# A change to a kernel

A Trainium2 kernel in raw Bass. Each change is traced through the code before it is run; then its result is given, and at the end why.

## The inputs

From the reference program:

~~~python
D_MODEL = 1024
BATCH = 1
SEQ = 256
DEPTH = 1
HEAD_DIM = D_MODEL // 16
GLA_HEADS = 4
GLA_DK = HEAD_DIM // 2
GLA_DV = HEAD_DIM
GLA_GATE_RANK = 16
GLA_GATE_TAU = 16.0
GLA_CHUNK = 64
CONV_CH = 4 * HEAD_DIM
CONV_GROUPS = 4
CONV_WIDTH = 31
DIFF_HEADS = 4
DIFF_D = HEAD_DIM
Q_BLOCK = 128
D_MIX = GLA_HEADS * GLA_DV + CONV_CH + DIFF_HEADS * 2 * DIFF_D
IN_SPLITS = (GLA_HEADS * GLA_DK, GLA_HEADS * GLA_DK, GLA_HEADS * GLA_DV, GLA_GATE_RANK,
             GLA_HEADS * GLA_DV, 2 * CONV_CH, DIFF_HEADS * 2 * DIFF_D,
             DIFF_HEADS * 2 * DIFF_D, DIFF_HEADS * 2 * DIFF_D)
N_IN = sum(IN_SPLITS)
N_GROUPS = 4
EXPERTS_PER_GROUP = 4
N_EXPERTS = N_GROUPS * EXPERTS_PER_GROUP
TOP_K = 2
D_EXPERT = D_MODEL // 4
EPS = 1e-6
DEPTH_2 = 2
HEAD_DIM_2 = D_MODEL // 16
NSA_HEADS = 8
NSA_KV_GROUPS = 2
FOX_HEADS = 4
MOBA_HEADS = 4
MIX_WIDTH = (NSA_HEADS + FOX_HEADS + MOBA_HEADS) * HEAD_DIM_2
ROPE_DIM = HEAD_DIM_2 // 4
ROPE_THETA = 500000.0
CMP_LEN = 32
def setup_inputs(seed=0):
    out = dict(first_inputs(seed))
    for name, value in second_inputs(seed + 1).items():
        if name != "x":
            out[name + "_2"] = value
    return out
def setup_inputs(seed=0):
    import zlib
    import numpy as np
    out = dict(_drawn_inputs(seed))
    spreads = {}
    factors = {'gla_norm_g': 5.258,
     'conv_norm_g': 5.446,
     'conv_norm_b': 8.0,
     'diff_qnorm_g': 2.752,
     'diff_knorm_g': 2.942,
     'diff_lq2': 8.0,
     'diff_subln_g': 2.906,
     'router_group_b': 6.696,
     'router_expert_b': 7.85,
     'norm_g_2': 3.64,
     'b_ada_2': 6.119,
     'fox_fbias_2': 64.0,
     'cmp_pos_2': 7.072}
    for name, (base, spread) in spreads.items():
        noise = np.random.default_rng([zlib.crc32(name.encode()), seed]).standard_normal(out[name].shape)
        drawn = base * np.exp(spread * noise) if base else spread * noise
        out[name] = __import__('jax').numpy.asarray(drawn.astype(out[name].dtype))
    for name, factor in factors.items():
        out[name] = (out[name] * factor).astype(out[name].dtype)
    return out
~~~

## The kernel

This version passes the check below. Parts that the changes do not touch are left out, as marked.

~~~python
from contextlib import ExitStack
import numpy as np
import concourse.bass as bass
from concourse import mybir
ALU = mybir.AluOpType
ACT = mybir.ActivationFunctionType
F32 = mybir.dt.float32
F32R = mybir.dt.float32r
I32 = mybir.dt.int32
X = mybir.AxisListType.X
# ... lines 11 to 18 stand in the diff
ROWS = [("glang", 64), ("cng", 256), ("cnb", 256), ("qn", 64), ("kn", 64), ("lq1", 64), ("lk1", 64),
        ("lq2", 64), ("lk2", 64), ("subg", 128), ("rb", 20), ("foxb", 8), ("inv", 8)]
def offsets(table):
# ... lines 22 to 28 left out
class Tok:
    def __init__(self, eng, sem=None, value=None):
        self.eng, self.sem, self.value, self.used = eng, sem, value, False
class Queues:
    def __init__(self, nc, sems):
        self.nc, self.sems = nc, sems
        self.q = {e: [] for e in sems}
# ... lines 36 to 42 stand in the diff
        def add(w):
            if w is None:
                return
            if isinstance(w, Tok):
                w.used = True
                flat.append(w)
            else:
                for v in w:
                    add(v)
        add(waits)
        if eng in self.bar:
            flat.append(self.bar.pop(eng))
# ... lines 55 to 61 stand in the diff
        flat = []
        def add(w):
            if w is None:
                return
            if isinstance(w, Tok):
                w.used = True
                flat.append(w)
            else:
                for v in w:
                    add(v)
        add(waits)
        n = self.dma_count.get(id(sem), 0) + 16
        self.dma_count[id(sem)] = n
        tok = Tok("dma", sem, n)
        self.q[eng].append((lambda e: fn(e).then_inc(sem, 16), flat, None))
        return tok
    def number(self):
        for eng, items in self.q.items():
            n = 0
            for _, _, tok in items:
                if tok is not None and tok.used:
                    n += 1
                    tok.sem, tok.value = self.sems[eng], n
    def run(self, eng, e):
        seen = {}
        for fn, waits, tok in self.q[eng]:
# ... lines 88 to 98 left out
class Build:
    def __init__(self, nc, io, order, dry, stage, dbg):
        self.nc, self.io, self.order, self.dry = nc, io, order, dry
        self.stage, self.dbg = stage, dbg
        self.asked = []
    def pe(self, fn, w=()):
        return self.Q.put("pe", fn, w)
    def dve(self, fn, w=(), chain=True):
        return self.Q.put("dve", fn, w, chain)
    def act(self, fn, w=(), chain=True):
        return self.Q.put("act", fn, w, chain)
    def pool(self, fn, w=(), chain=True):
# ... lines 111 to 116 stand in the diff
        return self.dve(lambda e: e.tensor_scalar(out, a, s1, s2, op0, op1), w, chain)
    def cp(self, out, a, w=(), chain=True):
        return self.dve(lambda e: e.tensor_copy(out, a), w, chain)
    def acopy(self, out, a, w=(), chain=True, scale=1.0):
        return self.act(lambda e: e.activation(out, a, ACT.Copy, scale=scale), w, chain)
    def af(self, out, a, f, w=(), chain=True, **kw):
        return self.act(lambda e: e.activation(out, a, f, **kw), w, chain)
    def mm(self, out, lhsT, rhs, start, stop, w=()):
        return self.pe(lambda e: e.matmul(out, lhsT, rhs, start=start, stop=stop), w)
    def tr(self, out, in_, w=()):
        ident = self.ident[0:in_.shape[0], 0:in_.shape[0]]
        return self.pe(lambda e: e.transpose(out, in_, ident), [w, self.cw])
    def debug(self, name, ap, w):
        if name in self.dbg and not self.dry:
            t = self.Q.dma("sp", lambda e: e.dma_start(self.dbg[name], ap), self.s_out, w)
            self.Q.bar = {e: t for e in ("pe", "dve", "act", "pool")}
    def load(self, n):
        key, width = self.order[n]
        slot = n % NRAW
        raw = self.raw[:, slot, 0:width]
        src = self.io["wu"][n, :, 0:width]
        self.loaded.append(self.Q.dma("sp", lambda e: e.dma_start(raw, src), self.s_raw[slot],
                                      self.rawfree[slot]))
        self.rawfree[slot] = None
    def split(self, n):
        key, width = self.order[n]
        slot, m = n % NRAW, self.nsplit % NSPL
        self.nsplit += 1
        raw = self.raw[:, slot, 0:width]
        hi, lo = self.whi[:, m, 0:width], self.wlo[:, m, 0:width]
        th = self.acopy(hi, raw, [self.loaded[n], self.splfree[m]], chain=False)
        tl = self.tt(lo, raw, hi.bitcast(F32), ALU.subtract, [self.loaded[n], th, self.splfree[m]], chain=False)
        self.rawfree[slot] = [th, tl]
        self.splfree[m] = None
        self.ready[n] = (m, th, tl)
    def take(self, key, width=UW, split=True):
        n = self.nunit
        self.nunit += 1
        self.asked.append((key, width))
        if self.dry:
            self.order.append((key, width))
            self.order_split[n] = split
        assert self.order[n] == (key, width)
        total = n + 1 if self.dry else len(self.order)
        self.ahead(n)
        return n
# ... lines 163 to 180 left out
    def give(self, n, tok):
        if self.order_split[n]:
            self.splfree[self.ready[n][0]] = tok
        else:
            self.rawfree[n % NRAW] = tok
    def lin_rows(self, bank, hT, kts, n, kt0, off, width, step, t, first, last, w=()):
# ... lines 187 to 189 left out
        for i, kt in enumerate(kts):
            wh = self.whi[:, m, off + i * step:off + i * step + width]
            wl = self.wlo[:, m, off + i * step:off + i * step + width]
            xh, xl = hi[:, kt, t * 128:t * 128 + 128], lo[:, kt, t * 128:t * 128 + 128]
            f = first and i == 0
            la = last and i == len(kts) - 1
            self.mm(bank, xh, wh, f, False, [w, th] if i == 0 else ())
            self.mm(bank, xl, wh, False, False)
            tok = self.mm(bank, xh, wl, False, la, [tl] if i == 0 else ())
        return tok
    def up(self, name, j, hT, hw, first):
        n1 = self.take((name, "a", j))
# ... lines 202 to 206 left out
        def tile(n, f, bank, w):
            m, th, tl = self.ready[n]
            for kt in range(8):
                c = kt * 256 + f * 128
                wh, wl = self.whi[:, m, c:c + 128], self.wlo[:, m, c:c + 128]
                self.mm(bank, wh, hi[:, kt, :], kt == 0, False, [w, th] if kt == 0 else ())
                self.mm(bank, wh, lo[:, kt, :], False, False)
                tok = self.mm(bank, wl, hi[:, kt, :], False, kt == 7, [tl] if kt == 0 else ())
# ... lines 215 to 219 left out
        self.give(n1, ta[1])
        n2 = self.take((name, "b", j))
# ... lines 222 to 229 stand in the diff
        return ta, tb
    def hidden(self, f, ta, tb, hi, lo, free, gate=None, gw=None):
# ... lines 232 to 234 left out
        t1 = self.af(s, self.ps[:, 4 + f, 0:256], ACT.Silu, [ta, self.silfree[r]], chain=False)
        self.bfree[4 + f] = t1
        late = self.modlate if f == 1 else None
        if gate is not None:
            t0 = self.tt(p, self.ps[:, 6 + f, 0:256], gate, ALU.mult, [tb, gw, self.silfree[r]], chain=False)
            self.bfree[6 + f] = [t0, late]
            t2 = self.tt(p, p, s, ALU.mult, [t1, t0], chain=False)
        else:
            t2 = self.tt(p, self.ps[:, 6 + f, 0:256], s, ALU.mult, [tb, t1, self.silfree[r]], chain=False)
            self.bfree[6 + f] = [t2, late]
        t3 = self.acopy(hi, p, [t2, free], chain=False)
        t4 = self.tt(lo, p, hi.bitcast(F32), ALU.subtract, [t3, free], chain=False)
        self.silfree[r] = [t3, t4]
        return [t3, t4]
    def rstd(self, out, ss, n, w):
        m = ss.shape[-1]
        t = self.ts(out, ss, 1.0 / n, ALU.mult, EPS, ALU.add, w)
        return self.pool(lambda e: e.tensor_tensor(out, out, self.mhalf[:, 0:m], ALU.pow), [t, self.cw])
    def norm_T(self, g, shift, gw):
        toks = []
        tn = []
        for t in range(2):
            tk = self.af(self.xn[:, t, :], self.x[:, t, :], ACT.Square, [self.xw, self.xnfree],
                         accum_out=self.st[:, t:t + 1])
            tn.append(tk)
        r = self.rstd(self.st[:, 2:4], self.st[:, 0:2], D, tn)
        for t in range(2):
            toks.append(self.ts(self.xn[:, t, :], self.x[:, t, :], self.st[:, 2 + t:3 + t], ALU.mult, w=[r]))
        last = None
        es = []
        for kp in range(4):
            b = kp
            for k in range(2):
                kt = 2 * kp + k
                for t in range(2):
                    o = self.ps[:, b, k * 256 + t * 128:k * 256 + t * 128 + 128]
                    tk = self.tr(o, self.xn[:, t, kt * 128:kt * 128 + 128], [toks[t], self.bfree[b]])
            for k in range(2):
                kt = 2 * kp + k
                src = self.ps[:, b, k * 256:k * 256 + 256]
                if shift is None:
                    e = self.ts(self.hT[:, kt, :], src, g[:, kt:kt + 1], ALU.mult, w=[tk, gw, self.mixfree], chain=False)
                else:
                    e = self.ts(self.hT[:, kt, :], src, g[:, kt:kt + 1], ALU.mult, shift[:, kt:kt + 1], ALU.add,
# ... lines 279 to 293 left out
    def T4(self, dst, srcs, w, free=None, b=7, scale=None, eng="dve"):
# ... lines 295 to 297 left out
        src = self.ps[0:srcs[0].shape[-1], b, 0:n * 128]
# ... lines 299 to 306 left out
    def attention(self, heads, vd, scale, w, emit, extra=None):
        G = 2
        n = len(heads)
        st = {}
        def scores(g):
            r = g % 2
            toks = []
            for i in range(G):
                qT, kT, V = heads[g * G + i]
                b = 2 * r + i
                bank = self.ps[:, b, :]
                m = [(bank[:, 0:128], qT[:, 0:128], kT[:, 0:128], 0, 0, 128),
                     (bank[:, 128:384], qT[:, 128:256], kT[:, 0:256], 1, 0, 256)]
                for (o, q_, k_, qt, k0, kn) in m:
                    first = self.mm(o, q_, k_, True, extra is None, [w, self.bfree[b]])
# ... lines 322 to 325 left out
            S = self.asb[:, r, :, :]
            ps2 = self.ps[:, 2 * r:2 * r + 2, 0:384]
            mask = self.mask[:, :].unsqueeze(1).to_broadcast([128, 2, 384])
# ... lines 329 to 335 left out
            t2 = self.dve(lambda e: e.tensor_reduce(mx[:, 1, :], S[:, :, 128:384], X, ALU.max), [ta], chain=False)
# ... lines 337 to 339 left out
            for i in range(G):
                for t in range(2):
                    a, z = (0, 128) if t == 0 else (128, 384)
                    te.append(self.af(P[:, i, a:z], S[:, i, a:z], ACT.Exp, [t3, self.apfree[r], self.arfree[r]], chain=False,
                                      scale=scale, bias=self.anm[:, r, t, i:i + 1],
# ... lines 345 to 349 left out
            st[g] = (te, tr)
        def values(g):
            r = g % 2
            te, tr = st[g]
# ... lines 354 to 387 left out
        scores(0)
        for g in range(n // G):
# ... lines 390 to 395 stand in the diff
        for kp in range(4):
            b = kp
            for k in range(2):
                kt = 2 * kp + k
                for t in range(2):
                    o = self.ps[:, b, k * 256 + t * 128:k * 256 + t * 128 + 128]
                    last = self.tr(o, src[:, t, kt * 128:kt * 128 + 128], [w, self.bfree[b]])
            dst = self.xnT[:, 2 * kp:2 * kp + 2, :].rearrange("p a b -> p (a b)")
            e = self.cp(dst, self.ps[:, b, :], [last, self.hfree], chain=False)
# ... lines 405 to 414 left out
    def proj_cb(self, name, ncols, hT, hw, evac):
        for c in range(0, ncols, 512):
            width = min(512, ncols - c)
            bt = [None, None]
            for half in range(2):
                n = self.take((name, c, half), 4 * width)
                for t in range(2):
                    b = (2 * (c // 512) + t) % 4
                    bt[t] = self.lin_rows(self.ps[:, b, 0:width], hT, range(4 * half, 4 * half + 4), n, 0, 0, width,
                                          width, t, half == 0, half == 1, [hw, self.bfree[b]] if half == 0 else [hw])
                self.give(n, bt[1])
# ... lines 426 to 434 stand in the diff
        t = self.dve(lambda e: e.tensor_reduce(st, sq, X, ALU.add), chain=True)
        r = self.rstd(st, st, gs, [t])
        return self.tt(y, y, st.unsqueeze(2).to_broadcast([128, ng, gs]), ALU.mult, [r])
    def negabs(self, out, a, w):
        return self.dve(lambda e: e.scalar_tensor_tensor(out, a, -1.0, a, ALU.mult, ALU.min), w, True)
    def log_sigmoid(self, z, a, w):
        self.negabs(a, z, w)
        t = self.Q.last["dve"]
        self.af(a, a, ACT.Exp, [t])
        t = self.af(a, a, ACT.Ln, bias=1.0)
        self.ts(z, z, 0.0, ALU.min)
        return self.tt(z, z, a, ALU.subtract, [t])
    def first_mixer(self):
        pj = self.pj1
        cw = self.cw
        hs = self.norm_T(self.col("mixg"), None, cw)
        pw = []
        def evac(c, t, bank, width, tk):
            if t == 0:
                e = self.acopy(pj[:, t, c:c + width], bank, [tk], chain=False)
            else:
# ... lines 456 to 464 stand in the diff
        qk = sc(0, [128, 2, 256])
        bb = sc(2, [128, 256])
# ... lines 467 to 472 left out
        st = self.att(4, [128, 2, 3, 128])
        glr = self.att(8, [16, 256])
        tq = self.T4(qk[:, 0, :], [pj[:, 0, 0:128], pj[:, 1, 0:128]], [pw, last], scale=float(32 ** -0.5), b=4)
# ... lines 476 to 478 left out
        t = self.mm(z, self.col("glaw")[0:16, :], glr, True, True, [tg, cw, self.bfree[7]])
        t = self.ts(aa, z, self.col("glab"), ALU.add, w=[t, cw])
        self.bfree[7] = t
        t = self.log_sigmoid(aa, bb, [t])
        t = self.ts(aa, aa, 1.0 / 16.0, ALU.mult)
        t = self.dve(lambda e: e.tensor_tensor_scan(bb, self.ones[:, 0:256], aa, 0.0, ALU.mult, ALU.add), [t], True)
        lv = []
        for li, s in enumerate([128, 64, 32, 16, 8, 4, 2, 1]):
# ... lines 487 to 489 left out
            lv.append(self.tt(dv, bv, bv[:, :, s - 1:s].to_broadcast([128, nb, 2 * s]), ALU.subtract, [t], chain=False))
        t = self.negabs(ke[:, :, :], ke[:, :, :], lv)
        t = self.af(ke[:, :, :], ke[:, :, :], ACT.Exp, [t])
        t1 = self.tt(qe, ke, qk[:, 0, :].unsqueeze(1).to_broadcast([128, 8, 256]), ALU.mult, [t, tq])
        t2 = self.tt(ke, ke, qk[:, 1, :].unsqueeze(1).to_broadcast([128, 8, 256]), ALU.mult, [t, t1, tk_])
        ob = self.ps[:, 6, :].rearrange("p (a b) -> p a b", b=64)
        stf = [None, None]
        mkf = None
        for h in range(4):
# ... lines 499 to 501 left out
            t = self.mm(b01, ke[P, 0, 0:128], qe[P, 0, 128:256], True, True, [t1, t2, self.bfree[4 + r]])
            e1 = self.acopy(st[:, r, 1, :], b01, [t, stf[r]], chain=False)
            self.bfree[4 + r] = e1
            ev = [e1]
            for blk in range(2):
                B = slice(128 * blk, 128 * blk + 128)
                for l in range(8):
                    bank = 2 * blk + l // 4
                    oo = self.ps[:, bank, (l % 4) * 128:(l % 4) * 128 + 128]
# ... lines 511 to 514 left out
                    t = self.mm(oo, a_, b_, True, True, [self.bfree[bank], t1, t2])
                e2 = self.tt(mk, self.ps[:, 2 * blk:2 * blk + 2, :].rearrange("p a (b c) -> p (a b) c", c=128),
                             self.gmask, ALU.mult, [t, cw])
                self.bfree[2 * blk] = self.bfree[2 * blk + 1] = e2
                ms = mk.rearrange("p l i -> p i l")
                dst = st[:, r, 2 * blk, :]
                ev.append(self.dve(lambda e, dst=dst, ms=ms: e.tensor_reduce(dst, ms, X, ALU.add), [stf[r]], True))
            v = [pj[:, t_, 256 + 64 * h:320 + 64 * h] for t_ in range(2)]
# ... lines 523 to 528 stand in the diff
        t = self.tt(o, o, self.row("glang").unsqueeze(1).to_broadcast([128, 8, 64]), ALU.mult, [cw])
        tz = self.af(osq, pj[:, :, 528:784], ACT.Silu, [t])
        for t_ in range(2):
# ... lines 532 to 535 left out
        dg = sc(9, [128, 4, 128])
# ... lines 537 to 539 left out
        t = self.af(z, pj[:, :, 1040:1296], ACT.Sigmoid, [t, mg])
# ... lines 541 to 546 left out
        dgf = [None] * 4
        n = 0
        for ct in range(2):
# ... lines 550 to 560 stand in the diff
            for ct in range(2):
                t = self.tr(self.ps[:, 2, (2 * t_ + ct) * 128:(2 * t_ + ct) * 128 + 128],
                            yf[:, ct, 128 * t_:128 * t_ + 128], [e, self.bfree[2]])
        bk = self.ps[:, 2, :].rearrange("p (a b) -> p a b", b=64)
        mu = self.st[:, 24:32]
# ... lines 566 to 568 left out
        self.ts(mu, mu, 1.0 / 64, ALU.mult)
        self.tt(y, y, mu.unsqueeze(2).to_broadcast([128, 8, 64]), ALU.subtract)
        self.group_norm(y, 8, 64, ysq, self.st[:, 16:24], [])
        y2 = y.rearrange("p (t c) d -> p t (c d)", t=2)
        self.tt(y2, y2, self.row("cng").unsqueeze(1).to_broadcast([128, 2, 256]), ALU.mult)
        t = self.tt(y2, y2, self.row("cnb").unsqueeze(1).to_broadcast([128, 2, 256]), ALU.add)
        m2 = self.af(self.mix[:, :, 256:512], y2, ACT.Silu, [t])
        lam = self.st[:, 32:36]
        l4 = self.row("lq1")[:, 0:64]
        lw = sc(15, [128, 2, 64])
        self.tt(lw[:, 0, :], self.row("lq1"), self.row("lk1"), ALU.mult, [cw])
        self.tt(lw[:, 1, :], self.row("lq2"), self.row("lk2"), ALU.mult)
        t = self.dve(lambda e: e.tensor_reduce(lam[:, 0:2], lw, X, ALU.add), [], True)
        t = self.af(lam[:, 0:2], lam[:, 0:2], ACT.Exp, [t])
        t = self.tt(lam[:, 2:3], lam[:, 1:2], lam[:, 0:1], ALU.subtract, [t])
        lamt = self.ts(lam[:, 3:4], lam[:, 2:3], -0.2, ALU.add)
        q = pj[:, :, 1296:2320]
        q4 = pj[:, :, 1296:2320].rearrange("p t (g d) -> p t g d", d=64)
        dsq = sc(16, [128, 2, 16, 64])
        ss = self.st2[:, 0:32].rearrange("p (t g) -> p t g", t=2)
        t = self.tt(dsq, q4, q4, ALU.mult, [m2, dgf])
        t = self.dve(lambda e: e.tensor_reduce(ss, dsq, X, ALU.add), [], True)
        r = self.rstd(self.st2[:, 0:32], self.st2[:, 0:32], 64, [t])
        for t_ in range(2):
            self.tt(q4[:, t_], q4[:, t_], ss[:, t_].unsqueeze(2).to_broadcast([128, 16, 64]), ALU.mult, [r])
            self.tt(q4[:, t_, 0:8], q4[:, t_, 0:8], self.row("qn").unsqueeze(1).to_broadcast([128, 8, 64]), ALU.mult)
            t = self.tt(q4[:, t_, 8:16], q4[:, t_, 8:16], self.row("kn").unsqueeze(1).to_broadcast([128, 8, 64]), ALU.mult)
        QK = sc(0, [128, 4, 2, 256])
        qw = []
        for h in range(4):
            c = 128 * h
            qw.append(self.T4(QK[:, h].rearrange("p a b -> p (a b)"), [q[:, 0, c:c + 128], q[:, 1, c:c + 128],
                      q[:, 0, 512 + c:640 + c], q[:, 1, 512 + c:640 + c]], [t], b=4 + h, eng="act" if h % 2 else "dve"))
# ... lines 602 to 607 left out
        def emit(i, t_, o_, ri, w):
            return self.ts(DO[:, t_, i, :], o_, ri, ALU.mult, w=w, chain=False)
# ... lines 610 to 618 left out
        self.group_norm(od, 8, 128, odq, self.st[:, 16:24], [t])
        self.ts(od, od, 0.8, ALU.mult)
        for t_ in range(2):
            m3 = self.tt(self.mix[:, t_, 512:1024].rearrange("p (h d) -> p h d", d=128), od[:, 4 * t_:4 * t_ + 4, :],
                         self.row("subg").unsqueeze(1).to_broadcast([128, 4, 128]), ALU.mult)
# ... lines 624 to 627 left out
        def evac2(c, t, bank, width, tk):
            e = self.tt(self.x[:, t, c:c + width], bank, self.x[:, t, c:c + width], ALU.add, [tk])
# ... lines 630 to 643 left out
    def moe(self):
        cw = self.cw
# ... lines 646 to 694 left out
        for p in range(8):
# ... lines 696 to 699 left out
            dst = gb[:, 2 * p:2 * p + 2, :].rearrange("p a b -> p (a b)")
# ... lines 701 to 708 left out
        def down(e_, hid):
# ... lines 710 to 724 left out
            self.give(n, tk)
# ... lines 726 to 728 left out
        for e_ in range(16):
# ... lines 730 to 734 left out
            self.fill()
            if prev is not None:
                down(e_ - 1, prev)
                self.fill()
            prev = hid
        self.hfree = tb[1]
        tk = down(15, prev)
        self.flush()
# ... lines 743 to 749 left out
                self.xw.append(e)
        self.hidfree = [tk, self.xw]
# ... lines 752 to 781 stand in the diff
            return None
        l, j, n = done[0][0], done[0][1], 2 * len(done)
        t = self.tt(self.mod2[:, 72 * l + 2 * j:72 * l + 2 * j + n], self.ps[:, bank, 256:256 + n],
                    self.col("bada")[:, 72 * l + 2 * j:72 * l + 2 * j + n], ALU.add, [w, self.cw], chain=False)
# ... lines 786 to 801 stand in the diff
        ng = self.col("ng2")[:, 24 * l:24 * l + 24].rearrange("p (i k) -> p i k", i=3)
        self.modw = self.dve(lambda e: e.scalar_tensor_tensor(m4[:, :, 1, :], m4[:, :, 1, :], 1.0, ng, ALU.add, ALU.mult),
                             [self.modt[l], self.cw], True)
    def gate_rows(self, i):
# ... lines 806 to 808 left out
        for c in range(2):
            for k in range(4):
                dgt = self.dgt[:, k, :]
                col = m4[:, i, 2, 4 * c + k:4 * c + k + 1]
                d = self.ts(dgt, self.ident, col, ALU.mult, f, ALU.mult, w=[self.modw, self.dgtf[k]], chain=False)
                self.dgtf[k] = tk = self.mm(self.ps[:, 4 + c, 128 * k:128 * k + 128], self.ones[:, 0:128], dgt, True, True,
# ... lines 815 to 819 left out
    def gated_add(self, i, t_, c, bank, tk):
        tmp = self.xn[:, t_, c:c + 512]
        a = self.tt(tmp, bank, self.gbc[:, c:c + 512], ALU.mult, [tk, self.gw, self.xnfree], chain=False)
# ... lines 823 to 827 left out
    def ffn(self, l, i):
# ... lines 829 to 831 left out
        for j in range(11):
            ta, tb = self.up(("ffn", l, i), j, (self.hhi, self.hlo), hs, False)
# ... lines 834 to 836 left out
            self.fill()
        self.hfree = tb[1]
        self.flush()
        self.gate_rows(2 * i)
        for j in range(11):
            n = self.take(("w2", l, i, j))
            m, th, tl = self.ready[n]
            for t_ in range(2):
                for c in range(2):
                    b = 2 * t_ + c
                    for k in range(2):
# ... lines 848 to 853 left out
                        self.mm(self.ps[:, b, :], hi, wh, s, False, [hid[ft], th, tl, self.bfree[b] if s else None])
                        self.mm(self.ps[:, b, :], lo, wh, False, False)
# ... lines 856 to 863 stand in the diff
            for c in range(2):
                self.bfree[2 * t_ + c] = self.gated_add(2 * i, t_, 512 * c, self.ps[:, 2 * t_ + c, :], tk)
        self.xnfree = None
        self.debug("xf%d%d" % (l, i), self.x[:, :, :], self.xw)
    def rope_tables(self):
        f = self.rsc
        pos, ang, k, r = f(0, [128, 2]), f(2, [128, 2, 8]), f(18, [128, 2, 8]), f(34, [128, 2, 8])
        self.cp(pos, self.posi, [self.cw])
        for t_ in range(2):
            self.ts(ang[:, t_, :], self.row("inv"), pos[:, t_:t_ + 1], ALU.mult)
        two_pi = 2 * np.pi
        c1 = 6.28125
        c2 = float(np.float32(int((two_pi - c1) * 2 ** 20) / 2 ** 20))
        c3 = float(np.float32(two_pi - c1 - c2))
        magic = 12582912.0
        for out, quarter, add in ((self.sinT, 0.0, 0.0), (self.cosT, 0.25, float(np.pi / 2))):
            self.ts(k, ang, float(1 / two_pi), ALU.mult, quarter, ALU.add)
            self.ts(k, k, magic, ALU.add)
            self.ts(k, k, magic, ALU.subtract)
# ... lines 883 to 885 left out
            self.ts(r, r, add, ALU.add)
            t = self.ts(r, r, 3.1415925, ALU.min, -3.1415925, ALU.max)
            t = self.af(out, r, ACT.Sin, [t])
# ... lines 889 to 891 left out
    def rope(self, lo, nh, w):
# ... lines 893 to 896 left out
        c = self.cosT.unsqueeze(2).to_broadcast(sh)
        s = self.sinT.unsqueeze(2).to_broadcast(sh)
        a, b, d, e = [self.rsc(64 + 160 * i, [128, 2, nh, 8]) for i in range(4)]
        self.tt(a, r1, c, ALU.mult, [w, self.ropew])
        self.tt(b, r2, s, ALU.mult, chain=False)
        self.tt(d, r1, s, ALU.mult, chain=False)
        self.tt(e, r2, c, ALU.mult, chain=False)
        t = self.tt(r1, a, b, ALU.subtract)
        return self.tt(r2, e, d, ALU.add)
    def mixer(self, l):
        pj = self.pj2
        cw = self.cw
# ... lines 909 to 927 left out
        A = sc(10, [128, 2, 16, 30])
# ... lines 929 to 935 left out
        for t_ in range(2):
            src = pj[:, t_, 0:512].rearrange("p (g h d) -> p h g d", g=2, d=64)
            wq.append(self.cp(QR[:, t_], src, [w0, self.mixfree], chain=False))
            src = pj[:, t_, 512:768].rearrange("p (j d) -> p j d", d=64).unsqueeze(2).to_broadcast([128, 4, 2, 64])
# ... lines 940 to 952 left out
        for kv in range(2):
# ... lines 954 to 958 left out
            src = self.ps[:, 4 + kv, :].rearrange("p (g t) -> p g t", g=2)
# ... lines 960 to 978 left out
        for kv in range(2):
            b = 4 + kv
            for half in range(2):
                n = self.take(("cw1", l, kv, half))
                m, wh_, wl_ = self.ready[n]
                for k in range(8):
                    kt = 8 * half + k
# ... lines 986 to 1057 left out
        for br, kc, vc in ((1, 0, 896), (2, 1, 1152)):
# ... lines 1059 to 1064 left out
            def emit(i, t_, o_, ri, w, br=br):
                c = cf[:, t_, i:i + 1]
                a = self.tt(c, ri, sg4[:, t_, i, br:br + 1], ALU.mult, [w[1], tsg, mixc], chain=False)
                dst = self.mix[:, t_, 64 * i:64 * i + 64]
# ... lines 1069 to 1081 left out
        src = self.ps[0:1, 4:6, :].rearrange("p a (b c) -> p (a b) c", c=256)
# ... lines 1083 to 1088 left out
        for base, dst in ((1304, QF), (2076, QM)):
# ... lines 1090 to 1142 left out
    def build(self):
        nc, io = self.nc, self.io
        with ExitStack() as ctx:
            def sb(name, shape, dt=F32):
                return ctx.enter_context(nc.sbuf_tensor(name, shape, dt))
            self.ps = ctx.enter_context(nc.psum_tensor("ps", [128, 8, 512], F32))[:, :, :]
            self.raw = sb("raw", [128, NRAW, UW])[:, :, :]
            self.whi = sb("whi", [128, NSPL, UW], F32R)[:, :, :]
            self.wlo = sb("wlo", [128, NSPL, UW], F32R)[:, :, :]
            self.x = sb("x", [128, 2, D])[:, :, :]
            def over(name, shape):
                at = (nc.sbuf_base + 31) // 32 * 32
                base = sb(name, shape)
# ... lines 1156 to 1175 left out
            self.mix = sb("mix", [128, 2, D])[:, :, :]
            mixf = self.mix.rearrange("p a b -> p (a b)")
            self.hT = mixf.rearrange("p (a b) -> p a b", b=256)
            self.sil = mixf[:, 0:1024].rearrange("p (a b) -> p a b", b=256)
            self.prd = mixf[:, 1024:2048].rearrange("p (a b) -> p a b", b=256)
# ... lines 1181 to 1187 stand in the diff
            cst = sb("cst", [128, NCST])
            def c_(name):
                a, n = CSOFF[name]
                return cst[:, a:a + n]
            self.ident, self.ones, self.mask = c_("ident"), c_("ones"), c_("mask")
            self.triu = c_("triu").rearrange("p (a b) -> p a b", a=2)
            self.mhalf, self.iom4 = c_("mhalf"), c_("iom4")
            self.cmask = c_("cmask").rearrange("p (a b) -> p a b", a=2)
            gf = greg[:, :]
            self.gmask = gf[:, 0:1024].rearrange("p (a b) -> p a b", b=128)
            self.sel16 = gf[0:16, 1024:3072].rearrange("p (a b) -> p a b", b=128)
            self.rw = sb("rw", [128, 8, 20])[:, :, :]
# ... lines 1200 to 1203 left out
            self.posi = sb("posi", [128, 2], I32)[:, :]
            self.st = sb("st", [128, 72])[:, :]
            self.st2 = sb("st2", [128, 48])[:, :]
            self.cosT = sb("cosT", [128, 2, 8])[:, :, :]
            self.sinT = sb("sinT", [128, 2, 8])[:, :, :]
            rs = sb("rs", [128, 1088])
            self.dgt = rs[:, 512:1024].rearrange("p (a b) -> p a b", b=128)
            an = sb("an", [128, 40])
# ... lines 1212 to 1216 left out
            def view(base, at, shape):
                n = int(np.prod(shape[1:]))
# ... lines 1219 to 1229 left out
            self.ahi = areg[:, 0:960].rearrange("p (a b c) -> p a b c", a=2, b=16)
            self.alo = areg[:, 960:1920].rearrange("p (a b c) -> p a b c", a=2, b=16)
# ... lines 1232 to 1237 stand in the diff
            self.nunit = self.nload = self.nahead = self.nsplit = 0
            self.upn = self.hr = 0
            self.loaded, self.ready = [], {}
            self.rawfree = [[] for _ in range(NRAW)]
            self.splfree = [[] for _ in range(NSPL)]
# ... lines 1243 to 1249 left out
            ld = lambda i, dst, src: self.Q.dma("act", lambda e: e.dma_start(dst, src), self.s_c[i])
            xt = [ld(0, self.x, io["x"].rearrange("b (t p) d -> p (b t) d", p=128))]
            self.xw = xt
# ... lines 1253 to 1261 stand in the diff
            self.Q.number()
            block = ctx.enter_context(nc.Block())
            Q = self.Q
            n_out = Q.dma_count.get(id(self.s_out), 0)
            @block.sync
            def _(e):
                Q.run("sp", e)
                e.wait_ge(self.s_out, n_out)
            @block.scalar
            def _(e):
                Q.run("act", e)
            @block.vector
            def _(e):
                Q.run("dve", e)
            @block.gpsimd
            def _(e):
                Q.run("pool", e)
            @block.tensor
            def _(e):
                Q.run("pe", e)
    def run_stages(self):
# ... lines 1283 to 1286 left out
        if s >= 3:
            self.rope_tables()
# ... lines 1289 to 1297 stand in the diff
                    self.ffn(l, 1)
                if s < 5:
                    break
        self.final()
CONSTS = [("ident", 128), ("ones", 256), ("mask", 384), ("triu", 512), ("mhalf", 32), ("iom4", 8), ("cmask", 30)]
CSOFF, NCST = offsets(CONSTS)
def constants():
    f = np.float32
    c = np.zeros((128, NCST), f)
    p = np.arange(128)
    def put(name, a):
        at, n = CSOFF[name]
        c[:, at:at + n] = np.asarray(a, f).reshape(128, n)
    put("ident", np.eye(128))
    put("ones", np.ones((128, 256)))
    k = np.arange(256)
    put("mask", np.concatenate([np.where(k[None, :128] <= p[:, None], 0, NEG),
                                np.where(k[None, :] <= 128 + p[:, None], 0, NEG)], 1))
    put("triu", np.stack([(128 * t + p[:, None] <= k[None, :]) for t in range(2)], 1))
    put("mhalf", np.full((128, 32), -0.5))
    put("iom4", np.tile(np.arange(4) - 4, (128, 2)))
    ce = np.arange(15) * 16 + 31
    put("cmask", np.stack([np.where(ce[None, :] <= 128 * t + p[:, None], 0, NEG) for t in range(2)], 1))
    c2 = np.zeros((128, 3072), f)
    g = np.zeros((128, 8, 128), f)
    j, i = p[:, None], p[None, :]
    for n, s in enumerate([64, 32, 16, 8, 4, 2, 1]):
        g[:, n, :] = (j // (2 * s) == i // (2 * s)) & (j % (2 * s) < s) & (i % (2 * s) >= s)
    g[:, 7, :] = np.eye(128)
    c2[:, 0:1024] = g.reshape(128, 1024)
# ... lines 1328 to 1330 left out
def tall(w):
    return w.reshape(w.shape[0] // 128, 128, -1).transpose(1, 0, 2).reshape(128, -1)
def unit(inp, key):
    name = key[0]
    kind = name[0] if isinstance(name, tuple) else name
    if kind in ("w_in", "w_out", "w_in2", "w_out2"):
        w = inp[{"w_in": "w_in", "w_out": "w_out", "w_in2": "w_in_2", "w_out2": "w_out_2"}[kind]][name[1]]
        c, half = key[1], key[2]
        return tall(w[512 * half:512 * half + 512, c:c + 512])
    if kind == "moe":
        w = inp["expert_w_gate" if key[1] == "a" else "expert_w_up"][0, name[1]]
        return tall(w)
    if kind == "down":
        return tall(inp["expert_w_down"][0, key[1]])
    if kind == "ffn":
        c = 256 * key[2] + (0 if key[1] == "a" else 2816)
        return tall(inp["ffn_w13_2"][name[1], name[2]][:, c:c + 256])
# ... lines 1348 to 1356 stand in the diff
    raise KeyError(key)
def stream(inp, order):
    out = np.zeros((len(order), 128, UW), np.float32)
# ... lines 1360 to 1365 stand in the diff
    f = np.float32
    colp = np.zeros((128, NCOL), f)
    def put(name, a):
        at, n = COFF[name]
        colp[0:a.shape[0], at:at + n] = a.reshape(a.shape[0], n)
    put("mixg", cols(inp["mix_norm_g"]))
    put("ffng", cols(inp["ffn_norm_g"]))
    put("ng2", cols(inp["norm_g_2"]))
    put("glab", cols(inp["gla_gate_b"]))
    put("convb", cols(inp["conv_b"]))
    put("convw", inp["conv_w"][0].T.reshape(2, 128, 31).transpose(1, 0, 2))
    put("c", cols(inp["c_2"]))
    put("bada", cols(inp["b_ada_2"]))
    put("pos", cols(inp["cmp_pos_2"]))
    put("glaw", inp["gla_gate_w"][0])
    rowp = np.zeros((1, NROW), f)
    def row(name, a):
        at, n = ROFF[name]
        rowp[0, at:at + n] = a.reshape(-1)
# ... lines 1385 to 1394 left out
    row("rb", np.concatenate([inp["router_group_b"][0], inp["router_expert_b"][0]]))
    row("foxb", inp["fox_fbias_2"])
    row("inv", np.float32(500000.0) ** (-np.arange(0, 16, 2, dtype=f) / f(16)))
    rw = np.concatenate([inp["router_group_w"][0], inp["router_expert_w"][0]], 1)
    rw = np.ascontiguousarray(rw.reshape(8, 128, 20).transpose(1, 0, 2))
    w2 = inp["cmp_w2_2"].reshape(2, 2, 2, 128, 64)
    wk = np.concatenate([w2[:, 0], w2[:, 0]], -1).transpose(2, 0, 1, 3).reshape(128, 512)
    wv = w2[:, 1].transpose(2, 0, 1, 3).reshape(128, 256)
    cw2 = np.ascontiguousarray(np.concatenate([wk, wv], 1))
    pos = np.ascontiguousarray(inp["positions_2"].reshape(2, 128).T)
    c, c2 = constants()
    return {"x": np.ascontiguousarray(inp["x"]), "colp": colp, "rowp": rowp, "rw": rw, "cw2": cw2, "pos": pos,
            "cst": c, "cst2": c2, "fing": np.ascontiguousarray(inp["final_g_2"].reshape(1, D))}
SHAPES = {"x": (1, 256, D), "colp": (128, NCOL), "rowp": (1, NROW), "rw": (128, 8, 20), "cw2": (128, 768),
          "cst": (128, NCST), "cst2": (128, 3072), "fing": (1, D)}
def program(nc, order, split, stage=9, dbg=None):
# ... lines 1411 to 1416 stand in the diff
    b.order_split = split if order else {}
    if order is None:
# ... lines 1419 to 1421 left out
def kernel(**inputs):
    import concourse.bacc as bacc
    from concourse.bass_utils import run_bass_kernel_spmd
    inp = {k: np.asarray(v) for k, v in inputs.items()}
    order, split = program(bacc.Bacc("TRN2", target_bir_lowering=False, num_devices=1), None, None)
    nc = bacc.Bacc("TRN2", target_bir_lowering=False, num_devices=1)
# ... lines 1428 to 1432 stand in the diff
~~~

## The check

Each version is built for the chip and then run in the instruction-level simulator with its race detector on. The run must end, and the outputs must be finite and agree with the reference within bounds. A version can fail by a data race, a semaphore race, a deadlock, NaN or inf, wrong values, a read of memory that it has not written, or a refusal by the build. The simulator fills memory that was never written with NaN and refuses most reads of bytes that still belong to an earlier tile.

## Change 1, to the kernel above

~~~diff
--- before.py
+++ after.py
@@ -11,8 +11,10 @@
 D = 1024
 EPS = 1e-6
 UW = 2048
-NRAW = 5
+NRAW = 4
+NADA = 2
 NSPL = 3
+NACC = 4
 NEG = -3.0e38
 COLS = [("mixg", 8), ("ffng", 8), ("ng2", 48), ("glab", 1), ("convb", 2), ("convw", 62),
         ("c", 8), ("bada", 144), ("pos", 64), ("glaw", 128)]
@@ -36,7 +38,6 @@
         self.last = {}
         self.dma_count = {}
         self.bar = {}
-        self.label, self.marks = "", []
     def put(self, eng, fn, waits=(), chain=False):
         tok = Tok(eng)
         flat = []
@@ -55,7 +56,6 @@
         if chain and eng in self.last:
             add(self.last[eng])
         self.q[eng].append((fn, flat, tok))
-        self.marks.append((eng, len(self.q[eng]) - 1, self.label))
         self.last[eng] = tok
         return tok
     def dma(self, eng, fn, sem, waits=()):
@@ -111,6 +111,8 @@
         return self.Q.put("pool", fn, w, chain)
     def tt(self, out, a, b, op, w=(), chain=True):
         return self.dve(lambda e: e.tensor_tensor(out, a, b, op), w, chain)
+    def ptt(self, out, a, b, op, w=()):
+        return self.pool(lambda e: e.tensor_tensor(out, a, b, op), w, False)
     def ts(self, out, a, s1, op0, s2=None, op1=None, w=(), chain=True):
         if op1 is None:
             return self.dve(lambda e: e.tensor_scalar(out, a, s1, None, op0), w, chain)
@@ -222,8 +224,8 @@
         tb = [None, None]
         done = []
         for f in range(2):
-            if f == 1 and self.accs:
-                done, tk = self.sum_acc(7)
+            if f == 1 and len(self.accs) > 1:
+                done, tk = self.sum_acc(7, 1)
             tb[f] = tile(n2, f, self.ps[:, 6 + f, 0:256], [hw, self.bfree[6 + f]])
         self.give(n2, tb[1])
         self.modlate = self.put_mod(7, done, tb[1])
@@ -390,6 +392,9 @@
             if g + 1 < n // G:
                 scores(g + 1)
             out += values(g)
+            if self.nada < self.adagoal:
+                self.fill(3)
+                self.flush(keep=1)
         return out
     def to_T(self, src, w):
         es, last = [], None
@@ -426,9 +431,9 @@
             for t in range(2):
                 b = (2 * (c // 512) + t) % 4
                 self.bfree[b] = evac(c, t, self.ps[:, b, 0:width], width, bt[t])
-            if self.filling:
-                self.fill()
-                self.flush()
+            if self.nada < self.adagoal:
+                self.fill(2)
+                self.flush(keep=1)
         return bt[1]
     def group_norm(self, y, ng, gs, sq, st, w):
         self.tt(sq, y, y, ALU.mult, w)
@@ -456,9 +461,7 @@
                 e = self.cp(pj[:, t, c:c + width], bank, [tk], chain=False)
             pw.append(e)
             return e
-        self.filling = True
         last = self.proj_cb(("w_in", 0), 2832, (self.hhi, self.hlo), hs, evac)
-        self.filling = False
         self.hfree = last
         self.debug("pj1", pj[:, :, :], pw)
         sc = self.scr
@@ -523,6 +526,8 @@
             self.mm(ob[:, h, :], st[:, r, 0, :], v[0], True, True, [ev, self.bfree[6]])
             self.mm(ob[:, 4 + h, :], st[:, r, 1, :], v[0], True, False)
             stf[r] = t = self.mm(ob[:, 4 + h, :], st[:, r, 2, :], v[1], False, True)
+            self.fill(4)
+            self.flush(keep=1)
         t = self.cp(o, ob, [t])
         self.bfree[6] = t
         self.group_norm(o, 8, 64, osq, self.st[:, 16:24], [t])
@@ -550,11 +555,13 @@
             for k in range(31):
                 r = n % 4
                 c = self.col("convw")[:, 31 * ct + k:31 * ct + k + 1]
-                d = self.pool(lambda e, r=r, c=c: e.tensor_scalar(dg[:, r, :], self.ident, c, None, ALU.mult),
-                              [cw, dgf[r], t2 if n < 4 else None, stf], chain=False)
+                d = self.ts(dg[:, r, :], self.ident, c, ALU.mult, w=[cw, dgf[r], t2 if n < 4 else None, stf], chain=False)
                 dgf[r] = tt_ = self.mm(self.ps[:, ct, 0:256], dg[:, r, :], zT[:, ct, k:k + 256], k == 0, k == 30,
                                        [d, tz, self.bfree[ct]])
                 n += 1
+                if k % 8 == 7:
+                    self.fill(2)
+                    self.flush(keep=1)
             e = self.ts(yf[:, ct, :], self.ps[:, ct, 0:256], self.col("convb")[:, ct:ct + 1], ALU.add, w=[tt_])
             self.bfree[ct] = e
         for t_ in range(2):
@@ -752,30 +759,38 @@
         self.debug("x2", self.x[:, :, :], self.xw)
     def fill(self, k=1):
         for _ in range(k):
-            if not self.adaq:
+            if self.nada >= self.adagoal:
                 return
-            l, j = self.adaq.pop(0)
-            n = self.take(("ada", l, j), split=False)
-            slot, r = n % NRAW, self.nacc % 4
-            self.nacc += 1
-            w = self.raw[:, slot, :].rearrange("p (k c) -> p k c", k=8)
+            n = self.nada
+            self.nada += 1
+            l, j, half = n // 72, n // 2 % 36, n % 2
+            slot, r = n % NADA, (n // 2) % NACC
+            dst, src = self.adaw[:, slot, :], self.io["wada"][n]
+            ld = self.Q.dma("sp", lambda e, dst=dst, src=src: e.dma_start(dst, src), self.s_ada[slot], self.adafree[slot])
+            w = self.adaw[:, slot, :].rearrange("p (k c) -> p k c", k=4)
             acc = self.acc[:, r, :]
-            t = self.ts(acc, w[:, 0, :], self.ca[:, 0:1], ALU.mult, w=[self.loaded[n], self.cact, self.accfree[r]],
-                        chain=False)
-            for kt in range(1, 8):
-                t = self.dve(lambda e, w=w, acc=acc, kt=kt: e.scalar_tensor_tensor(
-                    acc, w[:, kt, :], self.ca[:, kt:kt + 1], acc, ALU.mult, ALU.add), [t], False)
-            self.give(n, t)
-            self.accs.append((l, j, r, t))
-    def sum_acc(self, bank):
+            c = self.ca[:, 4 * half:4 * half + 4].unsqueeze(2).to_broadcast([128, 4, 256])
+            first = [ld, self.cact]
+            t = self.ptt(w, w, c, ALU.mult, first)
+            t = self.ptt(w[:, 0:2, :], w[:, 0:2, :], w[:, 2:4, :], ALU.add, [t])
+            if half:
+                t = self.ptt(w[:, 0, :], w[:, 0, :], w[:, 1, :], ALU.add, [t])
+                t = self.ptt(acc, w[:, 0, :], acc, ALU.add, [t, self.adalast])
+            else:
+                t = self.ptt(acc, w[:, 0, :], w[:, 1, :], ALU.add, [t, self.accfree[r]])
+            self.adafree[slot] = self.adalast = t
+            if half:
+                self.accs.append((l, j, r, t))
+    def sum_acc(self, bank, keep):
         tk = None
-        for i, (l, j, r, t) in enumerate(self.accs):
+        out = self.accs[:max(0, len(self.accs) - keep)]
+        self.accs = self.accs[len(out):]
+        for i, (l, j, r, t) in enumerate(out):
             for k in range(2):
                 c = 256 + 2 * i + k
                 tk = self.mm(self.ps[:, bank, c:c + 1], self.acc[:, r, 128 * k:128 * k + 128], self.ones[:, 0:1],
                              True, True, [t, self.bfree[bank]])
             self.accfree[r] = tk
-        out, self.accs = self.accs, []
         return out, tk
     def put_mod(self, bank, done, w):
         if not done:
@@ -786,16 +801,17 @@
         for l, _, _, _ in done:
             self.modt[l] = t
         return t
-    def flush(self, bank=7):
-        if self.accs:
-            done, tk = self.sum_acc(bank)
+    def flush(self, bank=7, keep=0):
+        if len(self.accs) > keep:
+            done, tk = self.sum_acc(bank, keep)
             self.bfree[bank] = self.put_mod(bank, done, tk)
     def ada(self, l):
-        while self.adaq and self.adaq[0][0] == l:
+        while self.nada < 72 * (l + 1):
             self.fill()
-            if len(self.accs) >= 4:
-                self.flush()
+            if len(self.accs) >= 3:
+                self.flush(keep=1)
         self.flush()
+        self.adagoal = 144
         self.mod = self.mod2[:, 72 * l:72 * l + 72]
         self.debug("mod%d" % l, self.mod, [self.modt[l]])
         m4 = self.mod.rearrange("p (i s k) -> p i s k", i=3, s=3)
@@ -856,8 +872,8 @@
                         tk = self.mm(self.ps[:, b, :], hi, wl, False, j == 10 and k == 1)
             self.give(n, tk)
             if j < 10:
-                self.fill()
-                self.flush()
+                self.fill(1)
+                self.flush(keep=1)
         self.hidfree = [tk]
         self.xw = []
         for t_ in range(2):
@@ -1181,7 +1197,8 @@
             greg = sb("greg", [128, 3072])
             self.gbc = greg[:, 0:1024]
             self.mod2 = sb("mod", [128, 144])[:, :]
-            self.acc = sb("acc", [128, 4, 256])[:, :, :]
+            self.acc = sb("acc", [128, NACC, 256])[:, :, :]
+            self.adaw = sb("adaw", [128, NADA, 1024])[:, :, :]
             self.ca = sb("ca", [128, 8])[:, :]
             self.colp = sb("colp", [128, NCOL])[:, :]
             self.rowp = sb("rowp", [128, NROW])[:, :]
@@ -1232,6 +1249,7 @@
             sems = {e: ctx.enter_context(nc.semaphore("s_" + e)) for e in ("pe", "dve", "act", "pool", "sp")}
             self.s_raw = [ctx.enter_context(nc.semaphore(f"s_raw{i}")) for i in range(NRAW)]
             self.s_c = [ctx.enter_context(nc.semaphore(f"s_c{i}")) for i in range(8)]
+            self.s_ada = [ctx.enter_context(nc.semaphore(f"s_ada{i}")) for i in range(NADA)]
             self.s_out = ctx.enter_context(nc.semaphore("s_out"))
             self.s_fg = ctx.enter_context(nc.semaphore("s_fg"))
             self.Q = Queues(nc, sems)
@@ -1253,9 +1271,9 @@
             self.cw = [ld(1, self.colp, io["colp"]), ld(2, self.rowp, io["rowp"].to_broadcast([128, NROW])),
                        ld(3, cst[:, :], io["cst"]), ld(4, gf, io["cst2"]), ld(5, self.rw, io["rw"]),
                        ld(7, self.posi, io["pos"])]
-            self.adaq = [(l, j) for l in range(2) for j in range(36)]
-            self.accs, self.nacc, self.accfree, self.modt, self.modlate = [], 0, [None] * 4, [None] * 2, None
-            self.filling = False
+            self.nada, self.adafree, self.adalast = 0, [None] * NADA, None
+            self.adagoal = 72
+            self.accs, self.accfree, self.modt, self.modlate = [], [None] * NACC, [None] * 2, None
             self.cact = self.af(self.ca, self.col("c"), ACT.Silu, [self.cw])
             self.run_stages()
             self.left = nc.sbuf_usable_end - nc.sbuf_base
@@ -1289,9 +1307,7 @@
             for l in range(2):
                 if l == 0:
                     self.gbcfree = self.xw
-                self.Q.label = "ada%d" % l
                 self.ada(l)
-                self.Q.label = "ffn"
                 self.ffn(l, 0)
                 if s >= 4:
                     self.mixer(l)
@@ -1348,9 +1364,6 @@
     if kind == "w2":
         _, l, i, j = key
         return tall(inp["ffn_w2_2"][l, i][256 * j:256 * j + 256])
-    if kind == "ada":
-        _, l, j = key
-        return tall(inp["w_ada_2"][l][:, 256 * j:256 * j + 256])
     if kind == "cw1":
         _, l, kv, half = key
         return tall(inp["cmp_w1_2"][l, kv][1024 * half:1024 * half + 1024])
@@ -1360,6 +1373,9 @@
     for n, (key, width) in enumerate(order):
         out[n, :, :width] = unit(inp, key)
     return out
+def ada_stream(inp):
+    w = inp["w_ada_2"].reshape(2, 2, 4, 128, 36, 256)
+    return np.ascontiguousarray(w.transpose(0, 4, 1, 3, 2, 5)).reshape(144, 128, 1024)
 def cols(v):
     return np.ascontiguousarray(v.reshape(-1, 128).T)
 def small_inputs(inp):
@@ -1411,6 +1427,7 @@
     io = {k: nc.dram_tensor("in_" + k, s, F32, kind="ExternalInput").ap() for k, s in SHAPES.items()}
     io["pos"] = nc.dram_tensor("in_pos", (128, 2), I32, kind="ExternalInput").ap()
     io["wu"] = nc.dram_tensor("in_wu", (len(order) if order else 400, 128, UW), F32, kind="ExternalInput").ap()
+    io["wada"] = nc.dram_tensor("in_wada", (144, 128, 1024), F32, kind="ExternalInput").ap()
     io["out"] = nc.dram_tensor("out_0", (1, 256, D), F32, kind="ExternalOutput").ap()
     dd = {k: nc.dram_tensor("dbg_" + k, s, F32, kind="ExternalOutput").ap() for k, s in (dbg or {}).items()}
     b = Build(nc, io, order, order is None, stage, dd)
@@ -1428,5 +1445,6 @@
     program(nc, order, split)
     arrays = {"in_" + k: v for k, v in small_inputs(inp).items()}
     arrays["in_wu"] = stream(inp, order)
+    arrays["in_wada"] = ada_stream(inp)
     r = run_bass_kernel_spmd(nc, [arrays], core_ids=[0])
     return r.results[0]["out_0"]
~~~

### Trace

1. The diff in order, without judgement.
- Constants: `NRAW` 5 to 4, new `NADA = 2` and `NACC = 4`. Labels and marks leave `Queues`.
- `ptt`: Pool `tensor_tensor`, no chain.
- `up`: `sum_acc(7, 1)` when more than one sum is pending, bank 7.
- `attention`, `proj_cb`, GLA heads, conv taps: `fill(3)`, `fill(2)`, `fill(4)`, `fill(2)`, each with `flush(keep=1)` on bank 7.
- Conv diagonals `dg` move from Pool to Vector.
- `fill`: loads half units into `adaw` slots, semaphores `s_ada`, sums on Pool into `acc`.
- `sum_acc`/`flush`/`ada`: a keep count, and `adagoal` 72 then 144.
- Allocation: `adaw` [128, 2, 1024]; two semaphores `s_ada`, one `s_raw` fewer.
- Host: `ada_stream`, input `in_wada`, the "ada" unit key goes.

2. Space. `raw` loses one slot of 2048 × 4 = 8192 bytes per partition. `adaw` takes 2 × 1024 × 4 = 8192. `acc` keeps 4 × 256. Net growth is zero, and both sizes are multiples of 32, so the alignment in `over` is unaffected. Semaphores grow by one.

3. Host layout. `w_ada_2` per layer has 1024 rows and 36 × 256 columns. `reshape(2, 2, 4, 128, 36, 256)` gives (l, half, kt, p, j, c). `transpose(0, 4, 1, 3, 2, 5)` gives (l, j, half, p, kt, c), flattened to index 72l + 2j + half. `fill` decodes `n // 72, n // 2 % 36, n % 2`. n = 0 is (0,0,0); n = 71 is (0,35,1); n = 72 is (1,0,0); n = 143 is (1,35,1). The row is kt × 256 + c, as `"p (k c) -> p k c", k=4` reads it. `ca[:, 4 * half:4 * half + 4]` picks global k-tiles 0..3 or 4..7, and `cols` puts element 128k + p at column k. The arithmetic matches.

4. Loads and slots. n = 0 uses slot 0, no wait, `s_ada[0]` reaches 16. n = 1 uses slot 1. n = 2 uses slot 0 and waits on `adafree[0]`, the last Pool instruction of n = 0, which follows through its token chain the wait for 16. Only then does the second load raise the count to 32. One DMA is in flight per semaphore, so increments of two loads cannot mix, the hazard the Trainium skill describes in "DMA: Bandwidth & Descriptors". n = 143 uses slot 1 under the same rule. The lambda binds `dst=dst, src=src`, so it is not caught by late binding.

5. Pool instructions back to back. Does Pool read its own output too early? The Trainium skill, in "GPSIMD Engine Reference", warns that cores are not ordered against one another across instructions. Here every add names its predecessor: `[t]` on the fold, `[t, self.adalast]` on the half 1 sum, `[t, self.accfree[r]]` on the half 0 sum. Operands also keep the same partitions, so each core reads its own lines. In-place forms write the same positions they read: `w[:, 0:2, :]` with `w[:, 2:4, :]`, no shifted overlap. All operands are fp32 in SBUF, so the ban on PSUM for Pool is not touched. The body of `run`, which turns tokens into waits, is left out.

6. Half 1 reading `acc`: is the half 0 value written? Units 2m and 2m + 1 share `r = (n // 2) % 4`. Half 0 always precedes half 1, even when `fill(3)` or a goal splits them, since `nada` only increments. Goals 72 and 144 are even. `adalast` is the half 0 sum. A flush between halves sees only `accs`, into which just finished pairs are appended.

7. Can an `acc` slot be overwritten before it is summed? `accfree[r]` is stale if four sums are pending when a fifth begins. GLA: one kept, plus two from `fill(4)`, three pending, flushed to one. Attention: `fill(3)` adds at most two, three pending. `proj_cb` and conv: one kept plus one. MoE: the printed calls give at most two halves per expert, at most one sum, and `up` drains down to one when two are present. `ada`: at three pending it flushes to one. Slot m + 4 therefore starts only after sum m has its matmuls emitted, and `accfree[r] = tk` holds the write back. This closes.

8. `put_mod` writes a contiguous run from `done[0]`. Could a run span two layers? `adagoal` is 72 until `ada(0)` has run `self.flush()` with keep 0, so no l = 1 entry meets an l = 0 entry. Pending entries are in j order and removed from the front. `modt[l]` records the last Vector token, and the Vector queue is strict FIFO by the Trainium skill, so it covers the earlier columns.

9. Bank 7 columns 256 up. `sum_acc` issues start=True matmuls, which clear bits over the whole bank ("PSUM — Partial Sum Buffer" in the Trainium skill). Is another group open in bank 7? In `proj_cb` the flush comes after both halves, whose banks are 0..3. In GLA the open work is in banks 0..5 and 6; `z` in bank 7 was evacuated, with `self.bfree[7] = t` and `sum_acc` waiting on it. In conv the open group is `self.ps[:, ct, 0:256]`, bank 0 or 1, while the flush after k = 7, 15, 23 hits bank 7. In `up` the sums come before `tile(n2, 1, ...)`; its start clears bits, not the data, and `put_mod` waits on `tb[1]`. `late` joins `bfree[7]` in `hidden`.

10. Attention. `scores(g + 1)` uses banks 2r + i, within 0..3. The flush comes after `values(g)`, whose body is left out, so its bank 7 claims rest on `bfree[7]` upkeep that cannot be read. Whether a caller in `mixer` holds something in bank 7 without a `bfree` entry is likewise not printed. This stays a residual risk, not a finding.

11. Conv diagonals on Vector. First four: wait on `cw`, `t2`, `stf`, as before. Later: `dgf[r]`, the matmul that read the slot. The matmul waits on `d`. With n = 4, slot 0 waits on the matmul of n = 0. The scalar is a [128,1] fp32 column in SBUF, legal for `tensor_scalar`. The later `dsq` still waits on `dgf`.

12. Clobbered names. GLA's `self.cp(o, ob, [t])` needs the last head matmul; `fill` and `flush` have their own locals, so `t` is intact. Conv keeps `tt_`, the k = 30 matmul.

13. Deadlock. An SP load of n may hold weight loads behind it, but it waits only for Pool work already emitted, and each queue runs in emission order with tokens created earlier. Emission order is thus a topological order, and no cycle can form. `ada(1)` reaches 144 since `adagoal` is 144 by then, so the Python loop ends too.

14. Removed pieces. `adaq`, `nacc`, `filling` and the label have no remaining printed reader. With `NRAW = 4`, lists and semaphores are sized by the constant; `ahead` is left out. `in_wada` is declared with (144, 128, 1024) and supplied under that name, in the dry build too.

15. Weighing. No printed line gives a fault. The riskiest new access is the Pool rewrite of `adaw` and `acc` against the next load and the summing matmuls, closed by `self.adafree[slot] = self.adalast = t` and by the `self.accfree[r]` wait. What remains is unseen use of bank 7 around attention. The forecast is a pass.

Verdict before the run: it passes the check (chance of passing: 83 in 100).

### Result

The version passed the check.

## Why change 1 passed

A near version was refused by the build:

~~~text
ValueError: I-5979: Engine Pool is invalid for TensorScalarPtr instruction. Must be DVE. A scalar_tensor_tensor runs only on the Vector engine (DVE), and the compiler refuses the program. Use nc.vector.scalar_tensor_tensor
  line 1289, in build: @block.gpsimd
  line 1291, in _: Q.run("pool", e)
  line 96, in run: ins = fn(e)
  line 775, in <lambda>: t = self.pool(lambda e, w=w, c=c, k4=k4, acc=acc: e.scalar_tensor_tensor(
~~~

From that version to this one (the hunks that bear on the fault; 14 others are left out):

~~~diff
--- before.py
+++ after.py
@@ -112,4 +112,6 @@
     def tt(self, out, a, b, op, w=(), chain=True):
         return self.dve(lambda e: e.tensor_tensor(out, a, b, op), w, chain)
+    def ptt(self, out, a, b, op, w=()):
+        return self.pool(lambda e: e.tensor_tensor(out, a, b, op), w, False)
     def ts(self, out, a, s1, op0, s2=None, op1=None, w=(), chain=True):
         if op1 is None:
@@ -762,17 +767,16 @@
             slot, r = n % NADA, (n // 2) % NACC
             dst, src = self.adaw[:, slot, :], self.io["wada"][n]
-            ld = self.Q.dma("sp", lambda e: e.dma_start(dst, src), self.s_ada[slot], self.adafree[slot])
+            ld = self.Q.dma("sp", lambda e, dst=dst, src=src: e.dma_start(dst, src), self.s_ada[slot], self.adafree[slot])
             w = self.adaw[:, slot, :].rearrange("p (k c) -> p k c", k=4)
             acc = self.acc[:, r, :]
-            t = None
-            for k4 in range(4):
-                kt = 4 * half + k4
-                c = self.ca[:, kt:kt + 1]
-                if kt == 0:
-                    t = self.pool(lambda e, w=w, c=c, k4=k4, acc=acc: e.tensor_scalar(acc, w[:, k4, :], c, None, ALU.mult),
-                                  [ld, self.cact, self.accfree[r]], False)
-                else:
-                    t = self.pool(lambda e, w=w, c=c, k4=k4, acc=acc: e.scalar_tensor_tensor(
-                        acc, w[:, k4, :], c, acc, ALU.mult, ALU.add), [ld, t if t else self.adalast], False)
+            c = self.ca[:, 4 * half:4 * half + 4].unsqueeze(2).to_broadcast([128, 4, 256])
+            first = [ld, self.cact]
+            t = self.ptt(w, w, c, ALU.mult, first)
+            t = self.ptt(w[:, 0:2, :], w[:, 0:2, :], w[:, 2:4, :], ALU.add, [t])
+            if half:
+                t = self.ptt(w[:, 0, :], w[:, 0, :], w[:, 1, :], ALU.add, [t])
+                t = self.ptt(acc, w[:, 0, :], acc, ALU.add, [t, self.adalast])
+            else:
+                t = self.ptt(acc, w[:, 0, :], w[:, 1, :], ALU.add, [t, self.accfree[r]])
             self.adafree[slot] = self.adalast = t
             if half:
~~~

The riskiest change is the adaLN weight sum, which moves from Vector to Pool. On Vector it used `scalar_tensor_tensor`. The near version kept that call through `self.pool(lambda e, w=w, c=c, k4=k4, acc=acc: e.scalar_tensor_tensor(` for every `kt` other than 0, and the build refused it. The message states the rule: this instruction runs only on the Vector engine.

This version uses only `e.tensor_tensor` inside `ptt`: a product with `c` broadcast to [128, 4, 256], then folding adds. The operands are fp32 in SBUF. `rstd` already issued a Pool `tensor_tensor`.

Pool order is held by tokens: each step names its predecessor, `self.adalast` joins half 1 to half 0, and `self.adafree[slot] = self.adalast = t` keeps the next load off a slot in use. `self.accfree[r]` keeps half 0 off an unsummed slot. Pending sums reach at most three before a flush, against `NACC = 4`.

The near version had a second defect, not run: `lambda e: e.dma_start(dst, src)` is called after the loop has rebound both names, so in `fill(2)` both loads would use the last slot and source. `dst=dst, src=src` prevents that here.

On a chip. No chip run of this version is shown, and a pass in the simulator leaves that open.

The trace in hindsight. The forecast was right. Steps 4 to 7 carried it: load reuse, the Pool token chain, the half order and the pending count. Step 4 also closed the late binding, which the near version still had. Step 5 left a gap: it checked dtype, memory and order, but not whether Pool accepts the opcode, which is the fault the near version's message names. It fell to the new `ptt` calls being `tensor_tensor`. Steps 5, 10 and 14 met left-out lines (`run`, the rest of `values` and `mixer`, `ahead`). The result settles the bank 7 doubt of step 10 for the simulator only.

To carry over. When a sum moves from Vector to Pool, check that Pool accepts each opcode, as it does not for `scalar_tensor_tensor`, then check the token chain on the shared buffers. When queued lambdas are created in a loop, check that each binds its loop values.
